# A change to a kernel

A Trainium2 kernel in raw Bass. Each change is traced through the code before it is run; then its result is given, and at the end why.

## The inputs

From the reference program:

~~~python
D_MODEL = 1024
BATCH = 1
SEQ = 1024
DEPTH = 2
RET_HEADS = 4
RET_DK = 128
RET_DV = 256
RET_CHUNK = 128
RET_QK_W = RET_HEADS * RET_DK
RET_V_W = RET_HEADS * RET_DV
DN_HEADS = 8
DN_DK = 128
DN_DV = 128
DN_CHUNK = 64
DN_QK_W = DN_HEADS * DN_DK
DN_V_W = DN_HEADS * DN_DV
CONV_K = 4
CONV_W = 2 * DN_QK_W + DN_V_W
ROPE_BASE = 10000.0
EPS = 1e-6
SPLITS = (RET_QK_W, RET_QK_W, RET_V_W, RET_V_W,
          DN_QK_W, DN_QK_W, DN_V_W, DN_V_W, DN_HEADS, DN_HEADS,
          D_MODEL, D_MODEL)
IN_W = sum(SPLITS)
kernel_name = "hybrid_retention_gated_deltanet_parallel"
_drawn_inputs = setup_inputs
def setup_inputs(seed: int = 0) -> dict:
    key = jax.random.key(seed)
    ks = jax.random.split(key, 12)
    f32 = jnp.float32
    x = jax.random.normal(ks[0], (BATCH, SEQ, D_MODEL), f32)
    norm_gain = 1.0 + 0.02 * jax.random.normal(ks[1], (DEPTH, D_MODEL), f32)
    w_in = jax.random.normal(ks[2], (DEPTH, D_MODEL, IN_W), f32) * D_MODEL ** -0.5
    conv_w = jax.random.normal(ks[3], (DEPTH, CONV_K, CONV_W), f32) * CONV_K ** -0.5
    a_log = jnp.log(jax.random.uniform(ks[4], (DEPTH, DN_HEADS), f32, 1.0, 16.0))
    dt = jnp.exp(jax.random.uniform(ks[5], (DEPTH, DN_HEADS), f32, np.log(1e-3), np.log(1e-1)))
    dt_bias = dt + jnp.log(-jnp.expm1(-dt))
    dn_norm_gain = 1.0 + 0.02 * jax.random.normal(ks[6], (DEPTH, DN_DV), f32)
    w_up_ret = jax.random.normal(ks[7], (DEPTH, RET_V_W, D_MODEL), f32) * RET_V_W ** -0.5
    w_up_dn = jax.random.normal(ks[8], (DEPTH, DN_V_W, D_MODEL), f32) * DN_V_W ** -0.5
    w_out = jax.random.normal(ks[9], (DEPTH, D_MODEL, D_MODEL), f32) * D_MODEL ** -0.5
    final_gain = 1.0 + 0.02 * jax.random.normal(ks[10], (D_MODEL,), f32)
    return {"x": x, "norm_gain": norm_gain, "w_in": w_in, "conv_w": conv_w, "a_log": a_log,
            "dt_bias": dt_bias, "dn_norm_gain": dn_norm_gain, "w_up_ret": w_up_ret,
            "w_up_dn": w_up_dn, "w_out": w_out, "final_gain": final_gain}
def setup_inputs(seed=0):
    import zlib
    import numpy as np
    out = dict(_drawn_inputs(seed))
    spreads = {}
    factors = {'dn_norm_gain': 6.295, 'final_gain': 2.92}
    for name, (base, spread) in spreads.items():
        noise = np.random.default_rng([zlib.crc32(name.encode()), seed]).standard_normal(out[name].shape)
        drawn = base * np.exp(spread * noise) if base else spread * noise
        out[name] = __import__('jax').numpy.asarray(drawn.astype(out[name].dtype))
    for name, factor in factors.items():
        out[name] = (out[name] * factor).astype(out[name].dtype)
    return out
~~~

## The kernel

This version passes the check below. Parts that the changes do not touch are left out, as marked.

~~~python
from contextlib import ExitStack
import numpy as np
import concourse.bass as bass
from concourse import mybir
F32 = mybir.dt.float32
F32R = mybir.dt.float32r
ALU = mybir.AluOpType
ACT = mybir.ActivationFunctionType
P = 128
D_MODEL, SEQ, DEPTH = 1024, 1024, 2
KT = D_MODEL // P
HALF = 512
NHALF = SEQ // HALF
CPH = HALF // P
NCH = SEQ // P
RH, RDV = 4, 256
DH = 8
DK = 128
TAPS = 4
EPS = 1e-6
IN_W = 9232
RQ0, RK0, RV0, RZ0 = 0, 512, 1024, 2048
DQ0, DK0, DV0, DZ0 = 3072, 4096, 5120, 6144
BA0, GR0, GD0 = 7168, 7184, 8208
LEVELS = [2, 4, 8, 16, 32, 64]
BLK_BA, BLK_KVQ0, BLK_HEADS = 0, 2, 5
BLK_UPD = BLK_HEADS + 6 * DH - 3
BLK_RET = BLK_UPD + KT
BLK_UPR = BLK_RET + 6 * RH
BLK_OUT = BLK_UPR + KT
NBLK = BLK_OUT + KT
C_ID, C_UP, C_NEG, C_M1, C_LV, C_ONE = 0, P, 2 * P, 3 * P, 4 * P, 10 * P
C_ALL = 11 * P
ROW_CONV, ROW_NG, ROW_DN, ROW_FG = 0, 96, 104, 105
ROWS = 113
ARENA = 21056
class Signal:
    def __init__(self, handle, per):
        self.sem, self.per = handle, per
    def after(self, t, k):
        return t * self.per + (self.per + k)
# ... lines 42 to 62 left out
def deltanet_schedule(hf, fills):
    s = [("tokens",), 4, ("khat_back",), 2, ("grams",), 3, ("x_first",), 1]
    for n in range(len(LEVELS)):
        s += [("inv_y", n), 1, ("inv_xt", n), 2]
        if n < len(LEVELS) - 1:
            s += [("inv_x", n), 1 + n % 2]
    s += [("w",), 1]
    for c in range(CPH):
        s += [("v_new", c), 1, ("state_out", c), 1]
    s += [3, ("o_back",)]
    steps, left = [], fills
    for x in s:
        if isinstance(x, int):
            x = min(x, left)
            left -= x
            if x:
                steps.append(("fill", x))
        else:
            steps.append(x)
    if left:
        steps.insert(len(steps) - 1, ("fill", left))
    return steps
def build(nc, x, norm_gain, w_in, conv_w, a_log, dt_bias, dn_gain, w_up_ret, w_up_dn, w_out, final_gain,
          masks, rope, ret, out):
    ctx = ExitStack()
    with ctx:
        def sb(name, shape, dt=F32):
            return ctx.enter_context(nc.sbuf_tensor(name, shape, dt))
        def signal(name, per):
            s = Signal(ctx.enter_context(nc.semaphore(name)), per)
            signals.append(s)
            return s
        def plain(name):
            return ctx.enter_context(nc.semaphore(name))
# ... lines 97 to 108 left out
        dngh = sb("dngh", [P, 1])
        negh = sb("negh", [P, 16])
# ... lines 111 to 113 left out
        def bcast4(ap):
            return ap.unsqueeze(1).to_broadcast([P, CPH, P])
        place = {"at": 0}
        def plan():
            place["at"] = 0
# ... lines 119 to 135 left out
        kqv = ar("kqv", [P, 3, SEQ])
        sz = ar("sz", [P, SEQ])
        gate_t = ar("gate_t", [P, 2, HALF])
        sq = ar("sq", [P, 2, HALF])
# ... lines 140 to 142 left out
        nrm = ar("nrm", [P, 4, 8])
        kh, khT, kd, kw, vb = (ar(n, [P, CPH, P]) for n in ("kh", "khT", "kd", "kw", "vb"))
        dec, decb, egc, qd = (ar(n, [P, CPH, P]) for n in ("dec", "decb", "egc", "qd"))
        lT, aT, xT, xx, yy, nw = (ar(n, [P, CPH, P]) for n in ("lT", "aT", "xT", "xx", "yy", "nw"))
        t0 = ar("t0", [P, CPH, P])
        on = ar("on", [P, CPH, P])
# ... lines 149 to 188 left out
        dense_ps = ctx.enter_context(nc.psum_tensor("dense_ps", [P, 2, HALF], F32))
        wk = [ctx.enter_context(nc.psum_tensor(f"work{n}", [P, HALF], F32)) for n in range(6)]
        def chunks(bank):
            return wk[bank][:, :].rearrange("p (c t) -> p c t", c=CPH)
        x_dram = nc.dram_tensor("x_scratch", [KT, P, SEQ], F32)
        gate_dram = nc.dram_tensor("gate_scratch", [2, KT, P, SEQ], F32)
        y_dram = nc.dram_tensor("y_scratch", [KT, P, SEQ], F32)
        row_dram = nc.dram_tensor("row_scratch", [2, DH, SEQ], F32)
# ... lines 197 to 222 left out
        raw_ok = signal("raw_ready", 6)
        conv_s = signal("conv_steps", 24)
        th_ok = signal("tanh_ready", 8)
        kqv_ok = signal("kqv_ready", 6)
# ... lines 227 to 231 left out
        sq_ok = signal("squares_ready", 4)
        tok_ps = signal("tokens_psum", 2)
# ... lines 234 to 240 left out
        lT_ok, aT_ok, l1_ok = signal("lT_ready", 2), signal("attnT_ready", 2), signal("l1_ready", 2)
# ... lines 242 to 247 left out
        osq_ok, og_s, og_p, on_ok = signal("o_squares", 2), signal("o_norm_steps", 8), signal("o_power", 2), signal("o_normed", 2)
        ob_ps, ob_ok = signal("o_back_psum", 2), signal("o_ready", 2)
# ... lines 250 to 271 left out
        def settled(eng):
            eng.sem_inc(waited, 1)
        block = ctx.enter_context(nc.Block())
        def w_src(t, what, col=0):
            return what[t, :, bass.ds(col, P)].rearrange("(k p) n -> p k n", p=P)
# ... lines 277 to 282 left out
            def load_w(g, src, parts=1):
                eng.wait_ge(w_lo_ok.sem, w_lo_ok.after(g, 0))
                settled(eng)
                for a in range(parts):
                    ks = slice(a * KT // parts, (a + 1) * KT // parts)
                    eng.dma_start(w_raw[:, ks, :], src[:, ks, :]).then_inc(w_in_ok.sem, 16)
# ... lines 289 to 378 left out
        def _(eng):
            def turn(bank, blocks, cols_each=P):
                for c, src in enumerate(blocks):
                    mm = eng.transpose(wk[bank][:, c * P:(c + 1) * P], src, ident)
                return mm
# ... lines 384 to 402 left out
            def dense(*a, **kw):
                for _ in dense_pieces(*a, **kw):
                    pass
# ... lines 406 to 416 left out
            def norm_sums(t):
                for k in range(KT):
                    eng.wait_ge(n_sq.sem, n_sq.after(t, k + 1))
                    for b in range(NHALF):
                        mm = eng.matmul(wk[b][:, :], ones, nsq[:, k % 2, b * HALF:(b + 1) * HALF],
                                        start=(k == 0), stop=(k == KT - 1))
                    mm.then_inc(n_ps.sem, 1)
            with eng.Fori(0, DEPTH) as lay:
# ... lines 425 to 451 left out
                def delta_head(h, last):
                    t = eng.snap(l * DH + h)
                    m = eng.snap(n + h * 6)
                    def stream(hf):
                        js = range(3) if hf == 0 else range(0 if last else 3)
                        for j in js:
                            jj = 3 * hf + j
                            yield from dense_pieces(m + BLK_HEADS + jj, (BLK_HEADS + jj) % 2, act_hi, act_lo)
                    for hf in range(NHALF):
                        fills = stream(hf)
                        seg = slice(hf * HALF, (hf + 1) * HALF)
                        def ch(ap, c):
                            return ap[:, hf * HALF + c * P:hf * HALF + (c + 1) * P]
                        for step in deltanet_schedule(hf, 16 * (3 if hf == 0 or not last else 0)):
# ... lines 466 to 468 left out
                                    next(fills)
                            elif what == "tokens":
                                eng.wait_ge(sq_ok.sem, sq_ok.after(t, 2 * hf + 2))
                                eng.wait_ge(ob_ok.sem, ob_ok.after(t, hf))
                                for a in range(2):
                                    for c in range(CPH):
                                        eng.matmul(wk[2][:, CPH * a + c:CPH * a + c + 1],
                                                   sq[:, a, c * P:(c + 1) * P], ones[:, 0:1], start=True, stop=True)
                                turn(0, [ch(kqv[:, 0, :], c) for c in range(CPH)])
                                turn(1, [ch(kqv[:, 2, :], c) for c in range(CPH)]).then_inc(tok_ps.sem, 1)
                            elif what == "khat_back":
                                eng.wait_ge(kh_ok.sem, kh_ok.after(t, hf + 1))
                                turn(3, [kh[:, c, :] for c in range(CPH)]).then_inc(khb_ps.sem, 1)
                            elif what == "grams":
                                eng.wait_ge(khT_ok.sem, khT_ok.after(t, hf + 1))
                                for c in range(CPH):
                                    eng.matmul(wk[4][:, c * P:(c + 1) * P], khT[:, c, :], khT[:, c, :],
                                               start=True, stop=True)
                                for c in range(CPH):
                                    mm = eng.matmul(wk[5][:, c * P:(c + 1) * P], khT[:, c, :],
                                                    ch(kqv[:, 1, :], c), start=True, stop=True)
                                mm.then_inc(gram_ps.sem, 1)
                            elif what in ("x_first", "inv_x"):
# ... lines 492 to 501 left out
                            elif what == "inv_xt":
                                i = step[1]
                                eng.wait_ge(y_ok.sem, y_ok.after(t, 6 * hf + i + 1))
                                for c in range(CPH):
                                    mm = eng.matmul(wk[1][:, c * P:(c + 1) * P], yy[:, c, :], xT[:, c, :],
                                                    start=True, stop=True)
                                mm.then_inc(xt_ps.sem, 1)
# ... lines 509 to 542 left out
                                   .then_inc(o_ps.sem, 1)
                            elif what == "o_back":
                                eng.wait_ge(on_ok.sem, on_ok.after(t, hf + 1))
                                turn(2, [on[:, c, :] for c in range(CPH)]).then_inc(ob_ps.sem, 1)
                        for _ in fills:
                            pass
                with eng.Fori(0, DH - 1) as h:
# ... lines 550 to 560 left out
                        def ch(ap, c):
                            return ap[:, hf * HALF + c * P:hf * HALF + (c + 1) * P]
# ... lines 563 to 611 left out
        def _(eng):
            def norm_squares(t):
                for k in range(KT):
                    eng.wait_ge(xn_ok.sem, xn_ok.after(t * KT, 0))
                    eng.wait_ge(n_ps.sem, n_ps.after(t, k - 1))
                    eng.activation(nsq[:, k % 2, :], o_all[:, k, :], ACT.Square).then_inc(n_sq.sem, 1)
                eng.wait_ge(n_step.sem, n_step.after(t, 2))
                eng.activation(r0, ms, ACT.Ln).then_inc(n_act.sem, 1)
                eng.wait_ge(n_act.sem, n_act.after(t, 1))
                eng.activation(r1, r0, ACT.Exp, scale=-0.5).then_inc(n_act.sem, 1)
            eng.wait_ge(xin_ok, 2 * NCH)
            with eng.Fori(0, DEPTH) as lay:
# ... lines 624 to 650 left out
                def raw_evac(g, t, first, b, buf):
                    eng.wait_ge(dense_ok[b].sem, dense_ok[b].after(g, 1))
                    eng.wait_ge(conv_s.sem, conv_s.after(t, 8 if first == 4 else 0))
                    eng.activation(raw[:, buf, 3 + b * HALF:3 + (b + 1) * HALF], dense_ps[:, b, :], ACT.Copy)\
                       .then_inc(raw_ok.sem, 1)
                    eng.wait_ge(raw_ok.sem, raw_ok.after(t, first + b + 1))
                    eng.sem_inc(dense_free[b].sem, 1)
                def kqv_tanh(t, j, b):
                    i = 2 * j + b
                    eng.wait_ge(conv_s.sem, conv_s.after(t, 4 * (i + 1)))
                    eng.wait_ge(kqv_ok.sem, kqv_ok.after(t, i - 1))
                    eng.wait_ge(sz_ok.sem, sz_ok.after(t, 0))
                    eng.activation(th[:, b, :], acc[:, b, :], ACT.Tanh, scale=0.5).then_inc(th_ok.sem, 1)
                t0r = eng.snap(l * DH)
                for j, buf in ((0, 0), (1, 1), (2, 0)):
                    for b in range(NHALF):
                        raw_evac(n + BLK_KVQ0 + j, t0r, 2 * j, b, buf)
                        kqv_tanh(t0r, j, b)
                def delta_head(h, last):
                    t = eng.snap(l * DH + h)
                    m = eng.snap(n + h * 6)
                    def finish_half(hf, i):
                        j, b = i // 2, i % 2
                        g = m + (BLK_HEADS + 3 * hf + j)
                        if hf == 0:
                            eng.wait_ge(dense_ok[b].sem, dense_ok[b].after(g, 1))
                            if j == 0:
                                eng.wait_ge(sz_ok.sem, sz_ok.after(t, 0))
                                eng.wait_ge(kqv_ok.sem, kqv_ok.after(t, 6))
                                eng.activation(th[:, b, :], dense_ps[:, b, :], ACT.Tanh, scale=0.5)\
                                   .then_inc(th_ok.sem, 1)
                            else:
                                eng.wait_ge(gt_st[b].sem, gt_st[b].after(t, 16 * (j - 1)))
                                eng.activation(gate_t[:, b, :], dense_ps[:, b, :], ACT.Tanh, scale=0.5)\
                                   .then_inc(gt_ok.sem, 1)
                                eng.wait_ge(gt_ok.sem, gt_ok.after(t, 2 * (j - 1) + b + 1))
                                eng.sem_inc(dense_free[b].sem, 1)
                                eng.dma_start(gate_dram[j - 1, bass.ds(h, 1), :, b * HALF:(b + 1) * HALF]
                                              .rearrange("k p t -> p (k t)"), gate_t[:, b, :])\
                                   .then_inc(gt_st[b].sem, 16)
                        else:
                            raw_evac(g, t + 1, 2 * j, b, (0, 1, 0)[j])
                            kqv_tanh(t + 1, j, b)
                    for hf in range(NHALF):
                        seg = slice(hf * HALF, (hf + 1) * HALF)
                        pieces = 0
                        eng.wait_ge(kqv_ok.sem, kqv_ok.after(t, 6))
                        eng.wait_ge(tok_ps.sem, tok_ps.after(t, hf))
                        for a in range(2):
                            eng.activation(sq[:, a, :], kqv[:, a, seg], ACT.Square).then_inc(sq_ok.sem, 1)
                        for step in deltanet_schedule(hf, 16 * (3 if hf == 0 or not last else 0)):
                            what = step[0]
                            if what == "fill":
                                for i in range(pieces // KT, (pieces + step[1]) // KT):
                                    finish_half(hf, i)
                                pieces += step[1]
                            elif what == "tokens":
                                eng.wait_ge(row_in[0].sem, row_in[0].after(t, 16 * hf + 16))
                                eng.wait_ge(st_ok.sem, st_ok.after(t, CPH * hf))
                                eng.wait_ge(qd_ok.sem, qd_ok.after(t, hf))
                                eng.activation(egc.rearrange("p c t -> p (c t)"), gcb, ACT.Exp).then_inc(egc_ok.sem, 1)
                                eng.wait_ge(dif_ok.sem, dif_ok.after(t, 2 * hf + 2))
                                eng.wait_ge(aT_ok.sem, aT_ok.after(t, hf))
                                eng.activation(dec, t0, ACT.Exp).then_inc(dec_ok.sem, 1)
                            elif what == "khat_back":
                                eng.wait_ge(khb_ps.sem, khb_ps.after(t, hf + 1))
                                eng.activation(khT, chunks(3), ACT.Copy).then_inc(khT_ok.sem, 1)
                            elif what in ("x_first", "inv_x"):
                                i = 0 if what == "x_first" else step[1] + 1
                                eng.wait_ge(x_ps.sem, x_ps.after(t, 6 * hf + i + 1))
                                eng.activation(xx, chunks(2), ACT.Copy).then_inc(x_ok.sem, 1)
                            elif what == "w":
                                eng.wait_ge(w_ps.sem, w_ps.after(t, hf + 1))
                                eng.activation(nw, chunks(3), ACT.Copy, scale=-1.0).then_inc(nw_ok.sem, 1)
                            elif what == "state_out" and step[1] == CPH - 1:
                                eng.wait_ge(o_ps.sem, o_ps.after(t, CPH * hf + CPH))
                                eng.wait_ge(l1_ok.sem, l1_ok.after(t, hf + 1))
                                eng.activation(xx, chunks(1), ACT.Square).then_inc(osq_ok.sem, 1)
                with eng.Fori(0, DH - 1) as h:
                    delta_head(h, False)
                delta_head(DH - 1, True)
                def merge_streams(a):
# ... lines 733 to 805 left out
        def _(eng):
            def split_w(g, slot, inc=1):
                eng.wait_ge(w_in_ok.sem, w_in_ok.after(g, 16 * inc))
                eng.wait_ge(dense_ok[1].sem, dense_ok[1].after(g, -1))
                eng.tensor_copy(w_hi[:, slot, :, :], w_raw[:, :, :]).then_inc(w_hi_ok.sem, inc)
# ... lines 811 to 839 left out
            with eng.Fori(0, DEPTH) as lay:
# ... lines 841 to 877 left out
                    eng.wait_ge(b_rowps.sem, b_rowps.after(l, a + 1))
                    eng.tensor_copy(rows8[:, a, 0:HALF], wk[0][0:DH, :])
                    eng.tensor_copy(rows8[:, a, HALF:SEQ], wk[1][0:DH, :]).then_inc(b_rows.sem, 1)
                def conv(t, h, j, b, buf):
                    i = 2 * j + b
                    which = (1, 2, 0)[j]
                    slot = (0, 2, 1)[j]
                    eng.wait_ge(raw_ok.sem, raw_ok.after(t, i + 1))
                    eng.wait_ge(kqv_ok.sem, kqv_ok.after(t, i - 1))
                    for k in range(TAPS):
                        src = raw[:, buf, k + b * HALF:k + (b + 1) * HALF]
                        wcol = cols[:, bass.ds(ROW_CONV + 24 * k + 8 * which + h, 1)]
                        if k == 0:
                            eng.tensor_scalar(acc[:, b, :], src, wcol, None, ALU.mult).then_inc(conv_s.sem, 1)
                        else:
                            eng.wait_ge(conv_s.sem, conv_s.after(t, 4 * i + k))
                            eng.scalar_tensor_tensor(out=acc[:, b, :], in0=src, scalar=wcol, in1=acc[:, b, :],
                                                     op0=ALU.mult, op1=ALU.add).then_inc(conv_s.sem, 1)
                def silu(t, j, b):
                    i = 2 * j + b
                    slot = (0, 2, 1)[j]
                    eng.wait_ge(th_ok.sem, th_ok.after(t, i + 1))
                    if j != 2:
                        eng.wait_ge(tok_ps.sem, tok_ps.after(t, 0))
                    else:
                        eng.wait_ge(gram_ps.sem, gram_ps.after(t, 0))
                        eng.wait_ge(qd_ok.sem, qd_ok.after(t, 0))
                    eng.wait_ge(sq_ok.sem, sq_ok.after(t, 0))
                    eng.scalar_tensor_tensor(out=kqv[:, slot, b * HALF:(b + 1) * HALF], in0=th[:, b, :], scalar=1.0,
                                             in1=acc[:, b, :], op0=ALU.add, op1=ALU.mult).then_inc(kqv_ok.sem, 1)
# ... lines 908 to 914 left out
                def delta_head(h, last):
# ... lines 916 to 922 left out
                    def finish_half(hf, i):
                        j, b = i // 2, i % 2
                        idx = BLK_HEADS + 3 * hf + j
                        if b == 0:
                            split_w(m + idx + 1, (idx + 1) % 2)
                        if hf == 0:
                            if j == 0:
                                eng.wait_ge(th_ok.sem, th_ok.after(t, 6 + b + 1))
                                eng.wait_ge(ob_ok.sem, ob_ok.after(t, 0))
                                eng.scalar_tensor_tensor(out=sz[:, b * HALF:(b + 1) * HALF], in0=th[:, b, :],
                                                         scalar=1.0, in1=dense_ps[:, b, :], op0=ALU.add,
                                                         op1=ALU.mult).then_inc(sz_ok.sem, 1)
                                eng.wait_ge(sz_ok.sem, sz_ok.after(t, b + 1))
                                eng.sem_inc(dense_free[b].sem, 1)
                        else:
                            conv(t + 1, h + 1, j, b, (0, 1, 0)[j])
                            silu(t + 1, j, b)
                    for hf in range(NHALF):
                        cs = slice(CPH * hf, CPH * hf + CPH)
                        pieces = 0
                        def per_token(ap):
                            return ap.unsqueeze(2).to_broadcast([P, CPH, P])
                        for step in deltanet_schedule(hf, 16 * (3 if hf == 0 or not last else 0)):
                            what = step[0]
                            if what == "fill":
                                for i in range(pieces // KT, (pieces + step[1]) // KT):
                                    finish_half(hf, i)
                                pieces += step[1]
                            elif what == "tokens":
                                eng.wait_ge(tok_ps.sem, tok_ps.after(t, hf + 1))
                                eng.tensor_scalar(nrm[:, 0, :], wk[2][:, 0:8], 0.25, EPS, ALU.mult, ALU.add)\
                                   .then_inc(nrm_s.sem, 1)
                                if hf == 0:
                                    eng.wait_ge(hs_ok.sem, hs_ok.after(t, 1))
                                eng.scalar_tensor_tensor(out=vb, in0=chunks(1), scalar=0.5,
                                                         in1=per_token(hs[:, 0, cs]), op0=ALU.mult, op1=ALU.mult)\
                                   .then_inc(vb_ok.sem, 1)
                                eng.wait_ge(nrm_p.sem, nrm_p.after(t, hf + 1))
                                eng.scalar_tensor_tensor(out=kh, in0=chunks(0), scalar=0.5,
                                                         in1=per_token(nrm[:, 1, 0:CPH]), op0=ALU.mult, op1=ALU.mult)\
                                   .then_inc(kh_ok.sem, 1)
                            elif what == "grams":
                                eng.wait_ge(gram_ps.sem, gram_ps.after(t, hf + 1))
                                eng.wait_ge(decb_ok.sem, decb_ok.after(t, hf + 1))
                                eng.tensor_tensor(lT, chunks(4), decb, ALU.mult).then_inc(lT_ok.sem, 1)
                                eng.wait_ge(lT_ok.sem, lT_ok.after(t, hf + 1))
                                eng.tensor_tensor(t0, lT, bcast4(mk[:, C_M1:C_M1 + P]), ALU.mult).then_inc(l1_ok.sem, 1)
                                eng.wait_ge(l1_ok.sem, l1_ok.after(t, hf + 1))
                                eng.tensor_tensor(xT, t0, bcast4(ident), ALU.add).then_inc(xT_ok.sem, 1)
                                eng.tensor_tensor(aT, chunks(5), dec, ALU.mult).then_inc(aT_ok.sem, 1)
                            elif what == "inv_y":
                                i = step[1]
                                eng.wait_ge(y_ps.sem, y_ps.after(t, 6 * hf + i + 1))
# ... lines 976 to 987 left out
                            elif what == "state_out":
# ... lines 989 to 999 left out
                                                             op1=ALU.add).then_inc(st_ok.sem, 1)
                                if c == CPH - 1:
                                    k = 4 * hf
                                    pq = nrm[:, 1, CPH:8]
                                    eng.wait_ge(osq_ok.sem, osq_ok.after(t, hf + 1))
                                    eng.tensor_reduce(og[:, 0, :], xx, mybir.AxisListType.X, ALU.add).then_inc(og_s.sem, 1)
                                    eng.tensor_tensor(og[:, 1, :], pq, pq, ALU.mult).then_inc(og_s.sem, 1)
# ... lines 1007 to 1017 left out
                            elif what == "o_back":
                                eng.wait_ge(ob_ps.sem, ob_ps.after(t, hf + 1))
                                eng.scalar_tensor_tensor(
                                    out=o_all[:, bass.ds(h, 1), hf * HALF:(hf + 1) * HALF].rearrange("p k t -> p (k t)"),
                                    in0=wk[2][:, :], scalar=dngh[:, 0:1], in1=sz[:, hf * HALF:(hf + 1) * HALF],
                                    op0=ALU.mult, op1=ALU.mult).then_inc(ob_ok.sem, 1)
                with eng.Fori(0, DH - 1) as h:
                    delta_head(h, False)
                delta_head(DH - 1, True)
                def merge(a):
# ... lines 1028 to 1153 left out
        def _(eng):
            def split_w(g, slot, inc=1):
                eng.wait_ge(w_hi_ok.sem, w_hi_ok.after(g, inc))
                eng.tensor_tensor(w_lo[:, slot, :, :], w_raw[:, :, :], w_hi[:, slot, :, :].bitcast(F32), ALU.subtract)\
                   .then_inc(w_lo_ok.sem, inc)
            eng.memset(negh[:, :], -0.5).then_inc(pool_set, 1)
            eng.wait_ge(pool_set, 1)
            with eng.Fori(0, DEPTH) as lay:
# ... lines 1162 to 1171 left out
                def delta_head(h, last):
                    t = eng.snap(l * DH + h)
                    m = eng.snap(n + h * 6)
                    for hf in range(NHALF):
                        cs = slice(CPH * hf, CPH * hf + CPH)
                        pieces = 0
                        def per_token(ap):
                            return ap.unsqueeze(2).to_broadcast([P, CPH, P])
                        gcb3 = gcb.rearrange("p (c t) -> p c t", c=CPH)
                        for step in deltanet_schedule(hf, 16 * (3 if hf == 0 or not last else 0)):
                            what = step[0]
                            if what == "fill":
                                for i in range(pieces // KT, (pieces + step[1]) // KT):
                                    if i % 2 == 0:
                                        idx = BLK_HEADS + 3 * hf + i // 2
                                        split_w(m + idx + 1, (idx + 1) % 2)
                                pieces += step[1]
                            elif what == "tokens":
                                eng.wait_ge(row_in[0].sem, row_in[0].after(t, 16 * hf + 16))
                                eng.wait_ge(xT_ok.sem, xT_ok.after(t, 7 * hf - 6))
                                eng.tensor_tensor(t0, gcb3, bcast4(mk[:, C_NEG:C_NEG + P]), ALU.add)\
                                   .then_inc(dif_ok.sem, 1)
                                eng.wait_ge(hs_ok.sem, hs_ok.after(t, 1))
                                eng.wait_ge(dif_ok.sem, dif_ok.after(t, 2 * hf + 1))
                                eng.tensor_tensor(t0, t0, per_token(hs[:, 1, cs]), ALU.subtract)\
                                   .then_inc(dif_ok.sem, 1)
                                eng.wait_ge(nrm_s.sem, nrm_s.after(t, hf + 1))
                                eng.wait_ge(on_ok.sem, on_ok.after(t, hf))
                                eng.tensor_tensor(nrm[:, 1, :], nrm[:, 0, :], negh[:, 0:8], ALU.pow)\
                                   .then_inc(nrm_p.sem, 1)
                                eng.wait_ge(dec_ok.sem, dec_ok.after(t, hf + 1))
                                eng.wait_ge(row_in[1].sem, row_in[1].after(t, 16 * hf + 16))
                                eng.tensor_tensor(decb, dec, beb.rearrange("p (c t) -> p c t", c=CPH), ALU.mult)\
                                   .then_inc(decb_ok.sem, 1)
                                eng.wait_ge(egc_ok.sem, egc_ok.after(t, hf + 1))
                                eng.wait_ge(o_ps.sem, o_ps.after(t, CPH * hf))
                                eng.tensor_tensor(qd, kqv[:, 1, hf * HALF:(hf + 1) * HALF]
                                                  .rearrange("p (c t) -> p c t", c=CPH), egc, ALU.mult)\
                                   .then_inc(qd_ok.sem, 1)
                                eng.wait_ge(kh_ok.sem, kh_ok.after(t, hf + 1))
                                eng.tensor_tensor(kw, kh, per_token(hs[:, 2, cs]), ALU.mult).then_inc(kw_ok.sem, 1)
                                eng.tensor_tensor(kd, kh, per_token(hs[:, 3, cs]), ALU.mult).then_inc(kd_ok.sem, 1)
                            elif what == "state_out" and step[1] == CPH - 1:
                                eng.wait_ge(og_s.sem, og_s.after(t, 4 * hf + 4))
                                eng.tensor_tensor(og[:, 4, :], og[:, 3, :], negh[:, 0:CPH], ALU.pow).then_inc(og_p.sem, 1)
                with eng.Fori(0, DH - 1) as h:
                    delta_head(h, False)
                delta_head(DH - 1, True)
                def merge(a):
# ... lines 1221 to 1246 left out
_INS = ["x", "norm_gain", "w_in", "conv_w", "a_log", "dt_bias", "dn_norm_gain", "w_up_ret", "w_up_dn", "w_out",
        "final_gain"]
def kernel(**inputs):
# ... lines 1250 to 1255 left out
    for name, a in given.items():
        arrays[f"in_{name}"] = a
        args.append(nc.dram_tensor(f"in_{name}", a.shape, mybir.dt.from_np(a.dtype), kind="ExternalInput").ap())
    out = nc.dram_tensor("out_0", [1, SEQ, D_MODEL], F32, kind="ExternalOutput").ap()
# ... lines 1260 to 1263 left out
~~~

## The check

Each version is built for the chip and then run in the instruction-level simulator with its race detector on. The run must end, and the outputs must be finite and agree with the reference within bounds. A version can fail by a data race, a semaphore race, a deadlock, NaN or inf, wrong values, a read of memory that it has not written, or a refusal by the build. The simulator fills memory that was never written with NaN and refuses most reads of bytes that still belong to an earlier tile.

## Change 1, to the kernel above

~~~diff
--- before.py
+++ after.py
@@ -69,7 +69,7 @@
     s += [("w",), 1]
     for c in range(CPH):
         s += [("v_new", c), 1, ("state_out", c), 1]
-    s += [3, ("o_back",)]
+    s += [4, ("o_back",)]
     steps, left = [], fills
     for x in s:
         if isinstance(x, int):
@@ -469,23 +469,22 @@
                                     next(fills)
                             elif what == "tokens":
                                 eng.wait_ge(sq_ok.sem, sq_ok.after(t, 2 * hf + 2))
-                                eng.wait_ge(ob_ok.sem, ob_ok.after(t, hf))
                                 for a in range(2):
                                     for c in range(CPH):
                                         eng.matmul(wk[2][:, CPH * a + c:CPH * a + c + 1],
                                                    sq[:, a, c * P:(c + 1) * P], ones[:, 0:1], start=True, stop=True)
                                 turn(0, [ch(kqv[:, 0, :], c) for c in range(CPH)])
-                                turn(1, [ch(kqv[:, 2, :], c) for c in range(CPH)]).then_inc(tok_ps.sem, 1)
+                                turn(4, [ch(kqv[:, 2, :], c) for c in range(CPH)]).then_inc(tok_ps.sem, 1)
                             elif what == "khat_back":
                                 eng.wait_ge(kh_ok.sem, kh_ok.after(t, hf + 1))
                                 turn(3, [kh[:, c, :] for c in range(CPH)]).then_inc(khb_ps.sem, 1)
                             elif what == "grams":
                                 eng.wait_ge(khT_ok.sem, khT_ok.after(t, hf + 1))
                                 for c in range(CPH):
-                                    eng.matmul(wk[4][:, c * P:(c + 1) * P], khT[:, c, :], khT[:, c, :],
+                                    eng.matmul(wk[5][:, c * P:(c + 1) * P], khT[:, c, :], khT[:, c, :],
                                                start=True, stop=True)
                                 for c in range(CPH):
-                                    mm = eng.matmul(wk[5][:, c * P:(c + 1) * P], khT[:, c, :],
+                                    mm = eng.matmul(wk[4][:, c * P:(c + 1) * P], khT[:, c, :],
                                                     ch(kqv[:, 1, :], c), start=True, stop=True)
                                 mm.then_inc(gram_ps.sem, 1)
                             elif what in ("x_first", "inv_x"):
@@ -502,6 +501,8 @@
                             elif what == "inv_xt":
                                 i = step[1]
                                 eng.wait_ge(y_ok.sem, y_ok.after(t, 6 * hf + i + 1))
+                                if i == 0:
+                                    eng.wait_ge(ob_ok.sem, ob_ok.after(t, hf))
                                 for c in range(CPH):
                                     mm = eng.matmul(wk[1][:, c * P:(c + 1) * P], yy[:, c, :], xT[:, c, :],
                                                     start=True, stop=True)
@@ -543,7 +544,7 @@
                                    .then_inc(o_ps.sem, 1)
                             elif what == "o_back":
                                 eng.wait_ge(on_ok.sem, on_ok.after(t, hf + 1))
-                                turn(2, [on[:, c, :] for c in range(CPH)]).then_inc(ob_ps.sem, 1)
+                                turn(1, [on[:, c, :] for c in range(CPH)]).then_inc(ob_ps.sem, 1)
                         for _ in fills:
                             pass
                 with eng.Fori(0, DH - 1) as h:
@@ -661,11 +662,18 @@
                     eng.wait_ge(kqv_ok.sem, kqv_ok.after(t, i - 1))
                     eng.wait_ge(sz_ok.sem, sz_ok.after(t, 0))
                     eng.activation(th[:, b, :], acc[:, b, :], ACT.Tanh, scale=0.5).then_inc(th_ok.sem, 1)
+                def norm_inputs(t, hf):
+                    eng.wait_ge(kqv_ok.sem, kqv_ok.after(t, 5 + hf))
+                    eng.wait_ge(tok_ps.sem, tok_ps.after(t, hf))
+                    for a in range(2):
+                        eng.activation(sq[:, a, :], kqv[:, a, hf * HALF:(hf + 1) * HALF], ACT.Square)\
+                           .then_inc(sq_ok.sem, 1)
                 t0r = eng.snap(l * DH)
                 for j, buf in ((0, 0), (1, 1), (2, 0)):
                     for b in range(NHALF):
                         raw_evac(n + BLK_KVQ0 + j, t0r, 2 * j, b, buf)
-                        kqv_tanh(t0r, j, b)
+                        if (j, b) != (2, 1):
+                            kqv_tanh(t0r, j, b)
                 def delta_head(h, last):
                     t = eng.snap(l * DH + h)
                     m = eng.snap(n + h * 6)
@@ -690,19 +698,17 @@
                                    .then_inc(gt_st[b].sem, 16)
                         else:
                             raw_evac(g, t + 1, 2 * j, b, (0, 1, 0)[j])
-                            kqv_tanh(t + 1, j, b)
                     for hf in range(NHALF):
-                        seg = slice(hf * HALF, (hf + 1) * HALF)
                         pieces = 0
-                        eng.wait_ge(kqv_ok.sem, kqv_ok.after(t, 6))
-                        eng.wait_ge(tok_ps.sem, tok_ps.after(t, hf))
-                        for a in range(2):
-                            eng.activation(sq[:, a, :], kqv[:, a, seg], ACT.Square).then_inc(sq_ok.sem, 1)
                         for step in deltanet_schedule(hf, 16 * (3 if hf == 0 or not last else 0)):
                             what = step[0]
                             if what == "fill":
                                 for i in range(pieces // KT, (pieces + step[1]) // KT):
                                     finish_half(hf, i)
+                                if hf == 1:
+                                    for i in range((pieces - 4) // KT, (pieces + step[1] - 4) // KT):
+                                        if i >= 0:
+                                            kqv_tanh(t + 1, i // 2, i % 2)
                                 pieces += step[1]
                             elif what == "tokens":
                                 eng.wait_ge(row_in[0].sem, row_in[0].after(t, 16 * hf + 16))
@@ -718,14 +724,22 @@
                             elif what in ("x_first", "inv_x"):
                                 i = 0 if what == "x_first" else step[1] + 1
                                 eng.wait_ge(x_ps.sem, x_ps.after(t, 6 * hf + i + 1))
+                                if i == 0:
+                                    eng.wait_ge(og_s.sem, og_s.after(t, 4 * hf))
                                 eng.activation(xx, chunks(2), ACT.Copy).then_inc(x_ok.sem, 1)
                             elif what == "w":
                                 eng.wait_ge(w_ps.sem, w_ps.after(t, hf + 1))
                                 eng.activation(nw, chunks(3), ACT.Copy, scale=-1.0).then_inc(nw_ok.sem, 1)
                             elif what == "state_out" and step[1] == CPH - 1:
                                 eng.wait_ge(o_ps.sem, o_ps.after(t, CPH * hf + CPH))
-                                eng.wait_ge(l1_ok.sem, l1_ok.after(t, hf + 1))
                                 eng.activation(xx, chunks(1), ACT.Square).then_inc(osq_ok.sem, 1)
+                        if hf == 0:
+                            norm_inputs(t, 1)
+                        elif not last:
+                            norm_inputs(t + 1, 0)
+                            kqv_tanh(t + 1, 2, 1)
+                norm_inputs(t0r, 0)
+                kqv_tanh(t0r, 2, 1)
                 with eng.Fori(0, DH - 1) as h:
                     delta_head(h, False)
                 delta_head(DH - 1, True)
@@ -878,13 +892,14 @@
                     eng.wait_ge(b_rowps.sem, b_rowps.after(l, a + 1))
                     eng.tensor_copy(rows8[:, a, 0:HALF], wk[0][0:DH, :])
                     eng.tensor_copy(rows8[:, a, HALF:SEQ], wk[1][0:DH, :]).then_inc(b_rows.sem, 1)
-                def conv(t, h, j, b, buf):
+                def conv(t, h, j, b, buf, taps=range(TAPS)):
                     i = 2 * j + b
                     which = (1, 2, 0)[j]
                     slot = (0, 2, 1)[j]
-                    eng.wait_ge(raw_ok.sem, raw_ok.after(t, i + 1))
-                    eng.wait_ge(kqv_ok.sem, kqv_ok.after(t, i - 1))
-                    for k in range(TAPS):
+                    if 0 in taps:
+                        eng.wait_ge(raw_ok.sem, raw_ok.after(t, i + 1))
+                        eng.wait_ge(kqv_ok.sem, kqv_ok.after(t, i - 1))
+                    for k in taps:
                         src = raw[:, buf, k + b * HALF:k + (b + 1) * HALF]
                         wcol = cols[:, bass.ds(ROW_CONV + 24 * k + 8 * which + h, 1)]
                         if k == 0:
@@ -893,6 +908,8 @@
                             eng.wait_ge(conv_s.sem, conv_s.after(t, 4 * i + k))
                             eng.scalar_tensor_tensor(out=acc[:, b, :], in0=src, scalar=wcol, in1=acc[:, b, :],
                                                      op0=ALU.mult, op1=ALU.add).then_inc(conv_s.sem, 1)
+                def conv_ops(t, h, j, b, buf):
+                    return [lambda k=k: conv(t, h, j, b, buf, (k,)) for k in range(TAPS)]
                 def silu(t, j, b):
                     i = 2 * j + b
                     slot = (0, 2, 1)[j]
@@ -923,10 +940,15 @@
                     def finish_half(hf, i):
                         j, b = i // 2, i % 2
                         idx = BLK_HEADS + 3 * hf + j
+                        later = []
                         if b == 0:
-                            split_w(m + idx + 1, (idx + 1) % 2)
-                        if hf == 0:
-                            if j == 0:
+                            later.append(lambda: split_w(m + idx + 1, (idx + 1) % 2))
+                        if hf == 0 and j == 0:
+                            later.append(lambda: z_silu(b))
+                        if hf == 1:
+                            later += conv_ops(t + 1, h + 1, j, b, (0, 1, 0)[j])
+                        return later
+                    def z_silu(b):
                                 eng.wait_ge(th_ok.sem, th_ok.after(t, 6 + b + 1))
                                 eng.wait_ge(ob_ok.sem, ob_ok.after(t, 0))
                                 eng.scalar_tensor_tensor(out=sz[:, b * HALF:(b + 1) * HALF], in0=th[:, b, :],
@@ -934,42 +956,48 @@
                                                          op1=ALU.mult).then_inc(sz_ok.sem, 1)
                                 eng.wait_ge(sz_ok.sem, sz_ok.after(t, b + 1))
                                 eng.sem_inc(dense_free[b].sem, 1)
-                        else:
-                            conv(t + 1, h + 1, j, b, (0, 1, 0)[j])
-                            silu(t + 1, j, b)
                     for hf in range(NHALF):
                         cs = slice(CPH * hf, CPH * hf + CPH)
-                        pieces = 0
+                        pieces, later = 0, []
                         def per_token(ap):
                             return ap.unsqueeze(2).to_broadcast([P, CPH, P])
                         for step in deltanet_schedule(hf, 16 * (3 if hf == 0 or not last else 0)):
                             what = step[0]
                             if what == "fill":
                                 for i in range(pieces // KT, (pieces + step[1]) // KT):
-                                    finish_half(hf, i)
+                                    more = finish_half(hf, i)
+                                    if i % 2 == 0:
+                                        later = more[:1] + later + more[1:]
+                                    else:
+                                        later = later + more
+                                if hf == 1:
+                                    for i in range((pieces - 4) // KT, (pieces + step[1] - 4) // KT):
+                                        if i >= 0:
+                                            later.append(lambda i=i: silu(t + 1, i // 2, i % 2))
                                 pieces += step[1]
+                                continue
                             elif what == "tokens":
                                 eng.wait_ge(tok_ps.sem, tok_ps.after(t, hf + 1))
-                                eng.tensor_scalar(nrm[:, 0, :], wk[2][:, 0:8], 0.25, EPS, ALU.mult, ALU.add)\
+                                eng.tensor_scalar(nrm[:, 2 * hf, :], wk[2][:, 0:8], 0.25, EPS, ALU.mult, ALU.add)\
                                    .then_inc(nrm_s.sem, 1)
                                 if hf == 0:
                                     eng.wait_ge(hs_ok.sem, hs_ok.after(t, 1))
-                                eng.scalar_tensor_tensor(out=vb, in0=chunks(1), scalar=0.5,
+                                eng.scalar_tensor_tensor(out=vb, in0=chunks(4), scalar=0.5,
                                                          in1=per_token(hs[:, 0, cs]), op0=ALU.mult, op1=ALU.mult)\
                                    .then_inc(vb_ok.sem, 1)
                                 eng.wait_ge(nrm_p.sem, nrm_p.after(t, hf + 1))
                                 eng.scalar_tensor_tensor(out=kh, in0=chunks(0), scalar=0.5,
-                                                         in1=per_token(nrm[:, 1, 0:CPH]), op0=ALU.mult, op1=ALU.mult)\
+                                                         in1=per_token(nrm[:, 2 * hf + 1, 0:CPH]), op0=ALU.mult, op1=ALU.mult)\
                                    .then_inc(kh_ok.sem, 1)
                             elif what == "grams":
                                 eng.wait_ge(gram_ps.sem, gram_ps.after(t, hf + 1))
                                 eng.wait_ge(decb_ok.sem, decb_ok.after(t, hf + 1))
-                                eng.tensor_tensor(lT, chunks(4), decb, ALU.mult).then_inc(lT_ok.sem, 1)
+                                eng.tensor_tensor(lT, chunks(5), decb, ALU.mult).then_inc(lT_ok.sem, 1)
                                 eng.wait_ge(lT_ok.sem, lT_ok.after(t, hf + 1))
                                 eng.tensor_tensor(t0, lT, bcast4(mk[:, C_M1:C_M1 + P]), ALU.mult).then_inc(l1_ok.sem, 1)
                                 eng.wait_ge(l1_ok.sem, l1_ok.after(t, hf + 1))
                                 eng.tensor_tensor(xT, t0, bcast4(ident), ALU.add).then_inc(xT_ok.sem, 1)
-                                eng.tensor_tensor(aT, chunks(5), dec, ALU.mult).then_inc(aT_ok.sem, 1)
+                                eng.tensor_tensor(aT, chunks(4), dec, ALU.mult).then_inc(aT_ok.sem, 1)
                             elif what == "inv_y":
                                 i = step[1]
                                 eng.wait_ge(y_ps.sem, y_ps.after(t, 6 * hf + i + 1))
@@ -1000,7 +1028,7 @@
                                                              op1=ALU.add).then_inc(st_ok.sem, 1)
                                 if c == CPH - 1:
                                     k = 4 * hf
-                                    pq = nrm[:, 1, CPH:8]
+                                    pq = nrm[:, 2 * hf + 1, CPH:8]
                                     eng.wait_ge(osq_ok.sem, osq_ok.after(t, hf + 1))
                                     eng.tensor_reduce(og[:, 0, :], xx, mybir.AxisListType.X, ALU.add).then_inc(og_s.sem, 1)
                                     eng.tensor_tensor(og[:, 1, :], pq, pq, ALU.mult).then_inc(og_s.sem, 1)
@@ -1019,8 +1047,15 @@
                                 eng.wait_ge(ob_ps.sem, ob_ps.after(t, hf + 1))
                                 eng.scalar_tensor_tensor(
                                     out=o_all[:, bass.ds(h, 1), hf * HALF:(hf + 1) * HALF].rearrange("p k t -> p (k t)"),
-                                    in0=wk[2][:, :], scalar=dngh[:, 0:1], in1=sz[:, hf * HALF:(hf + 1) * HALF],
+                                    in0=wk[1][:, :], scalar=dngh[:, 0:1], in1=sz[:, hf * HALF:(hf + 1) * HALF],
                                     op0=ALU.mult, op1=ALU.mult).then_inc(ob_ok.sem, 1)
+                            for _ in range(2 if what in ("inv_x", "x_first") else 1):
+                                if later:
+                                    later.pop(0)()
+                        while later:
+                            later.pop(0)()
+                        if hf == 1 and not last:
+                            silu(t + 1, 2, 1)
                 with eng.Fori(0, DH - 1) as h:
                     delta_head(h, False)
                 delta_head(DH - 1, True)
@@ -1174,7 +1209,7 @@
                     m = eng.snap(n + h * 6)
                     for hf in range(NHALF):
                         cs = slice(CPH * hf, CPH * hf + CPH)
-                        pieces = 0
+                        pieces, splits = 0, []
                         def per_token(ap):
                             return ap.unsqueeze(2).to_broadcast([P, CPH, P])
                         gcb3 = gcb.rearrange("p (c t) -> p c t", c=CPH)
@@ -1183,9 +1218,9 @@
                             if what == "fill":
                                 for i in range(pieces // KT, (pieces + step[1]) // KT):
                                     if i % 2 == 0:
-                                        idx = BLK_HEADS + 3 * hf + i // 2
-                                        split_w(m + idx + 1, (idx + 1) % 2)
+                                        splits.append(BLK_HEADS + 3 * hf + i // 2 + 1)
                                 pieces += step[1]
+                                continue
                             elif what == "tokens":
                                 eng.wait_ge(row_in[0].sem, row_in[0].after(t, 16 * hf + 16))
                                 eng.wait_ge(xT_ok.sem, xT_ok.after(t, 7 * hf - 6))
@@ -1197,7 +1232,7 @@
                                    .then_inc(dif_ok.sem, 1)
                                 eng.wait_ge(nrm_s.sem, nrm_s.after(t, hf + 1))
                                 eng.wait_ge(on_ok.sem, on_ok.after(t, hf))
-                                eng.tensor_tensor(nrm[:, 1, :], nrm[:, 0, :], negh[:, 0:8], ALU.pow)\
+                                eng.tensor_tensor(nrm[:, 2 * hf + 1, :], nrm[:, 2 * hf, :], negh[:, 0:8], ALU.pow)\
                                    .then_inc(nrm_p.sem, 1)
                                 eng.wait_ge(dec_ok.sem, dec_ok.after(t, hf + 1))
                                 eng.wait_ge(row_in[1].sem, row_in[1].after(t, 16 * hf + 16))
@@ -1214,6 +1249,11 @@
                             elif what == "state_out" and step[1] == CPH - 1:
                                 eng.wait_ge(og_s.sem, og_s.after(t, 4 * hf + 4))
                                 eng.tensor_tensor(og[:, 4, :], og[:, 3, :], negh[:, 0:CPH], ALU.pow).then_inc(og_p.sem, 1)
+                            for idx in splits:
+                                split_w(m + idx, idx % 2)
+                            splits = []
+                        for idx in splits:
+                            split_w(m + idx, idx % 2)
                 with eng.Fori(0, DH - 1) as h:
                     delta_head(h, False)
                 delta_head(DH - 1, True)
~~~

### Trace

1. Hunks in order.
- Schedule: the last fill goes from 3 to 4.
- PE: tokens loses its `ob_ok` wait, and the v transposes go to `wk[4]`. The two grams swap banks 4 and 5. `inv_xt` 0 gains the `ob_ok` wait. `o_back` goes to `wk[1]`.
- ACT: squares move into `norm_inputs`, tanh is delayed, `x_first` gains an `og_s` wait, and the square of o loses `l1_ok`.
- DVE: work is queued in `later`, conv is cut into taps, silu is delayed, and `nrm` rows become `2*hf` and `2*hf+1`.
- Pool: splits are queued, with the same `nrm` rows.

2. Fill totals. The cumulative fill is 4, 6, 9, 10 through x_first, then 14, 19, 23, 28, 32, 35 after the levels. It is 36 after w, 44 after the four chunks, and 48 at the end. So `left` reaches 0 and `o_back` still follows piece 48. Pieces 8, 16, 24, 32, 40 and 48 fall in the fills after grams, xt1, y3, x4, s1 and s3.

3. Does PE need a weight split that DVE now holds back? The split queued at piece 8 pops at x_first, and PE needs it at piece 16. The one from piece 24 goes to the front (`more[:1] + later`) and pops at xt3, before piece 32. The one from piece 40 pops at v_new 2. Pool runs its own after the next non-fill step. In `finish_half`, `idx` and `b` belong to each call, and `k=k` and `i=i` are bound, so the closures carry the right values.

4. Could delayed z_silu starve `dense_free`? z_silu(0) pops with the split at x_first, while PE starts the next use of bank 0 at piece 16. z_silu(1) is queued at xt1's fill and pops at x1, ahead of piece 24. `th_ok` 7 and 8 come from ACT fills that depend on `kqv_ok.after(t, 6)`, met at the previous head's end. No cycle.

5. Half 1 is the tight interlock: ACT blocks in a fill until DVE pops a tap.
- Tanh 0 comes at piece 12, in the fill after xt0. Taps: x_first pops split and c0, y0 pops c1, xt0 pops c2, x0 pops c3 and silu 0. No DVE branch for x0 is printed in the visible part, and an x0 branch would be among lines 976-987; the `xx` copy is on ACT. DVE reaches c3 and ACT is released.
- Tanh 1 comes after y2 at piece 20. Taps 0 and 1 go at x1, tap 2 at y2, tap 3 after xt2. PE xt2 waits only `y_ok`, which DVE already gave.
- Tanh 2 comes at 28, after x3. Taps finish after xt4. y4's x copy was issued before the blocked fill.
- Tanh 3 comes at 36, after w. Its last tap pops after v_new 0; `nw` was already copied.
- Tanh 4 comes at 44, after state_out 3. Its last tap pops after o_back, where PE needs `on_ok`, and ACT's square preceded the fill. PE's last four pieces use dense bank 1, freed by raw_evac 3.
- Then silu 4 and conv 5 run in the while loop. conv 5 needs raw 6, issued by ACT after tanh 4. `norm_inputs(t + 1, 0)` waits five silus, then tanh 5 waits `conv_s` 24, then silu 5 ends the half.
Every wait is met by earlier work.

6. Index ranges: `(0 - 4) // 8` is -1 and `if i >= 0` drops it; `(48 - 4) // 8` is 5, so i runs 0 to 4. Tanh 5 and silu 5 come once each, at the half's end. For the first head of a layer, `if (j, b) != (2, 1)` skips tanh 5, and `norm_inputs(t0r, 0); kqv_tanh(t0r, 2, 1)` supplies it. The initial DVE calls are left out (lines 908 to 914), but silu 4 there needs only tanh 4, already issued.

7. Do five silus suffice for half 0's squares? k is slot 0 (i = 0, 1); q is slot 1 with first half i = 4. Slot 2 (v) is i = 2, 3. Grams and qd of half 0 read only q's first 512 columns. For half 1, `5 + hf` gives six. Silu 5 writes q columns 512 to 1023 while squares read 0 to 511. Overwriting earlier-head data is covered by silu's own `tok_ps`, `gram_ps`, `qd_ok` and `sq_ok` waits. `sq` itself is reused only after `tok_ps.after(t, hf)`.

8. `acc`, `th` and `raw`: tap 0 of conv i waits `kqv_ok.after(t, i - 1)`, so silu i-2, the last reader of that `acc` half, is finished. Tanh i has the same wait. raw_evac of j=2 waits eight conv steps; those pop by x1/xt2, long before piece 40. Later taps order on the same counter `4 * i + k`.

9. Removed `ob_ok` at tokens. Banks 0, 2 and 4 are overwritten next half. PE has waited `on_ok` for `o_back`, and sq_ok, posted after ACT's earlier copies, covers ACT's reads. Where `on` is written is left out. The visible state reduction precedes it, and DVE's queue is strict FIFO in the Trainium skill's TensorE page, so its earlier PSUM reads are behind that count. For a new head, the five-silu wait also follows o_back on DVE.

10. Bank 4: vb reads it on DVE before kh; grams waits `khT_ok`, which follows `kh_ok`. Then lT reads 5 and aT reads 4, matching the swapped writers. Which bank `inv_y` and `v_new` take is in left-out lines; a y in bank 4 would meet aT's read. The printed lines do not show that.

11. Bank 1: o_back writes it after `on_ok`, which follows the square's `osq_ok`. The next printed writer, `inv_xt` 0, now waits `ob_ok.after(t, hf)`, so DVE's read of `wk[1]` has ended. That o_back lies earlier in DVE's order, so no hang. What follows the last head (merge) is partly left out.

12. `xx`: the reduce reads it on DVE, and x_first now waits `og_s.after(t, 4 * hf)`, all four steps of the former half. The square reads chunks(1) and writes `xx`; `l1_ok` concerns `t0`, and l1 precedes the inversion anyway, so its loss opens nothing. `nrm` is [P, 4, 8]: rows 0 to 3 fit, each row written before the pow and scale that read it, with Pool waiting `nrm_s` and DVE `nrm_p`. `pq` uses the same row as kh.

13. Weighing: no fault follows from the printed lines. Riskiest is o_back's bank 1 against the next half's inversion, closed by `eng.wait_ge(ob_ok.sem, ob_ok.after(t, hf))` under `i == 0`. The residual doubt is the unseen bank of `inv_y`. A pass is forecast.

Verdict before the run: it passes the check (chance of passing: 82 in 100).

### Result

The version passed the check.

## Why change 1 passed

A near version deadlocked:

~~~text
DeadlockException: Deadlock detected!
simulate(): machine quiescent with 16 timeline(s) still parked — deadlock:
  Core 0: PL waits for DVE, DVE waits for PL.
  The program has branches, so an instruction said to be still to come may never run.
  Core 0: PL is stuck at I-8187 (TensorTensor, kernel.py:1188): w_hi_ready (Sem117) is 12 and must be >= 13. DVE I-5704 (TensorCopy, kernel.py:824) adds 2 on each pass of its loop, and DVE is stuck in that loop at I-6468; 42 more instructions would add to it.
  Core 0: DVE is stuck at I-6468 (TensorScalarPtr, kernel.py:1037): o_power (Sem184) is 3 and must be >= 4. PL I-8149 (TensorTensor, kernel.py:1247) adds 1 on each pas
~~~

From that version to this one (the hunks that bear on the fault; 3 others are left out):

~~~diff
--- before.py
+++ after.py
@@ -942,10 +942,10 @@
                         idx = BLK_HEADS + 3 * hf + j
                         later = []
+                        if b == 0:
+                            later.append(lambda: split_w(m + idx + 1, (idx + 1) % 2))
                         if hf == 0 and j == 0:
                             later.append(lambda: z_silu(b))
                         if hf == 1:
                             later += conv_ops(t + 1, h + 1, j, b, (0, 1, 0)[j])
-                        if b == 0:
-                            later.append(lambda: split_w(m + idx + 1, (idx + 1) % 2))
                         return later
                     def z_silu(b):
@@ -966,5 +966,9 @@
                             if what == "fill":
                                 for i in range(pieces // KT, (pieces + step[1]) // KT):
-                                    later += finish_half(hf, i)
+                                    more = finish_half(hf, i)
+                                    if i % 2 == 0:
+                                        later = more[:1] + later + more[1:]
+                                    else:
+                                        later = later + more
                                 if hf == 1:
                                     for i in range((pieces - 4) // KT, (pieces + step[1] - 4) // KT):
~~~

The easiest break is the queued weight split, because Pool's `split_w` waits on `w_hi_ok`, posted by DVE's split, and DVE later waits on Pool's `ALU.pow`.

In the near version DVE's split was appended behind the conv taps, and Pool reached its split before its pow (where Pool's split stood in its loop is not printed). `o_power` 3, wanted 4, matches `after(0, 2)`: the second half of the first head (that DVE wait is not printed).

Recounting that half: piece 40 comes in the fill after state_out 1, with DVE's queue empty. It queues four taps, then the split. v_new 2, state_out 2 and v_new 3 pop three taps. In state_out 3 DVE waits for `og_p` before popping anything, with one tap still ahead of the split. Pool, stuck at `w_hi_ready` 12 of 13, cannot reach its pow. The message gives this mutual wait; that the stuck split is piece 40's is likely.

Here `later.append(lambda: split_w(...))` comes first in its list and `more[:1] + later` puts it ahead of the queue, so it pops at v_new 2, before DVE needs the pow. Postponing Pool's split alone would still place it after v_new 2, before the pow (not run). The rule, from the code and message: no engine may wait for work queued behind the other engine's wait, if that wait needs something that the first engine posts only after its own wait.

On a chip. No chip run of this version is shown, and a pass in the simulator leaves that open.

The trace in hindsight. The forecast was right. Step 3 decided it: the piece 40 split "pops at v_new 2", and Pool's runs "after the next non-fill step". It tested that order only against PE's need for weights; the Pool pow that DVE awaits in state_out 3, the cycle the near run shows, was not named. Step 5 covered the ACT and PE interlock and closed with "Every wait is met by earlier work". Steps 9 and 10 rested on left-out lines (where `on` is written, the bank of `inv_y`), step 5 on an unseen x0 branch, step 6 on the initial calls. The pass settles those doubts for the simulator only.

To carry over. When work is postponed into a queue popped between steps, count the pops up to each wait on another engine, and check that nothing that engine needs before it can post is still queued behind that wait.
